# A change to a kernel

A Trainium2 kernel in raw Bass. Each change is traced through the code before it is run; then its result is given, and at the end why.

## The inputs

From the reference program:

~~~python
D_MODEL = 1024
BATCH = 1
SEQ = 256
DEPTH = 1
N_META = 16
EPS = 1e-6
BLOCK = 128
D_RNN = D_MODEL
RG_BLOCKS = 8
RG_BS = D_RNN // RG_BLOCKS
CONV_W = 4
RG_C = 8.0
MLA_HEADS = 16
Q_LORA = 384
KV_LORA = 256
QK_NOPE = 64
QK_ROPE = 32
V_DIM = 64
ROPE_BASE = 10000.0
PEER_HEADS = 8
PEER_NKEYS = 128
PEER_EXPERTS = PEER_NKEYS * PEER_NKEYS
PEER_QDIM = 256
PEER_TOPK = 16
IN_SIZES = (D_RNN, D_RNN, Q_LORA, KV_LORA, QK_ROPE, D_MODEL, D_MODEL)
IN_SPLITS = tuple(int(s) for s in np.cumsum(IN_SIZES)[:-1])
D_IN = int(sum(IN_SIZES))
DEPTH_2 = 2
N_A_LAYERS = DEPTH_2 // 2
N_B_LAYERS = DEPTH_2 - N_A_LAYERS
D_FF = ((8 * D_MODEL // 3) + 127) // 128 * 128
CONV_WIDTH = 31
HEAD_DIM = 128
N_HEADS = D_MODEL // HEAD_DIM
MOBA_BLOCK = 256
MOBA_TOPK = 3
Q_CHUNK = 32
RMS_EPS = 1e-6
LN_EPS = 1e-5
MACARON_WEIGHT = 0.5
NEG_INF = -1e30
_drawn_inputs = setup_inputs
def setup_inputs(seed=0):
    out = dict(first_inputs(seed))
    for name, value in second_inputs(seed + 1).items():
        if name != "x":
            out[name + "_2"] = value
    return out
def setup_inputs(seed=0):
    import zlib
    import numpy as np
    out = dict(_drawn_inputs(seed))
    spreads = {}
    factors = {'norm1_g': 3.36,
     'rg_ba': 8.0,
     'rg_bx': 6.246,
     'q_norm_g': 6.457,
     'kv_norm_g': 6.664,
     'final_g': 4.05,
     'ffn_norm_post_2': 3.606,
     'mix_norm_pre_2': 3.025,
     'mix_norm_post_2': 2.845,
     'conv_ln_b_2': 2.671,
     'kv_norm_2': 4.657,
     'norm2_g': 5.156,
     'conv_b_in_2': 4.89,
     'conv_b_dw_2': 3.556}
    for name, (base, spread) in spreads.items():
        noise = np.random.default_rng([zlib.crc32(name.encode()), seed]).standard_normal(out[name].shape)
        drawn = base * np.exp(spread * noise) if base else spread * noise
        out[name] = __import__('jax').numpy.asarray(drawn.astype(out[name].dtype))
    for name, factor in factors.items():
        out[name] = (out[name] * factor).astype(out[name].dtype)
    return out
~~~

## The kernel

This version passes the check below. Parts that the changes do not touch are left out, as marked.

~~~python
from contextlib import ExitStack
import numpy as np
import concourse.bass as bass
from concourse import mybir
F32 = mybir.dt.float32
F32R = mybir.dt.float32r
BF16 = mybir.dt.bfloat16
U32 = mybir.dt.uint32
ALU = mybir.AluOpType
ACT = mybir.ActivationFunctionType
AX = mybir.AxisListType.X
P = 128
D = 1024
DT = D // P
META = 16
SEQ = 256
T = META + SEQ
# ... lines 18 to 22 left out
PH, NK, TOPK = 8, 128, 16
# ... lines 24 to 27 left out
TAPS = 31
CHUNK = 8 * P
RING = 3
AHEAD = 2
LOWEST = -3.0e38
VEC = {}
_at = 0
# ... lines 35 to 41 stand in the diff
STAGES = [("xr", 8), ("ckv", 2), ("kr", 1), ("cq", 3), ("gr", 8), ("grnn", 6), ("uq", 6), ("grnn6", 1), ("uk", 2),
          ("grnn7", 1), ("uv", 2), ("gatt", 8), ("wro", 8), ("wao", 8), ("wout", 8), ("wq", 16),
          ("u", NK), ("v", NK), ("ffn0", 3 * MT), ("cin", 16), ("cout", 8), ("ffn1", 3 * MT),
          ("ffn2", 3 * MT), ("k2", 8), ("v2", 8), ("qo", 16), ("ffn3", 3 * MT)]
BASE = {}
_at = 0
for _name, _n in STAGES:
    BASE[_name] = _at
# ... lines 50 to 58 left out
def build(nc, stream, vecs, rows_in, taps_in, rgw, h0_in, tokens_in, keys_in, rope_in, mask_in, dist_in, iota_in, ident_in,
          out):
    ctx = ExitStack()
    with ctx:
        def sb(name, shape, dt=F32):
            return ctx.enter_context(nc.sbuf_tensor(name, shape, dt))
        sems = {}
        def sem(name):
            if name not in sems:
                sems[name] = ctx.enter_context(nc.semaphore(name))
            return sems[name]
# ... lines 70 to 75 left out
        arena = sb("arena", [P, NK * SEQ])
        vec = sb("vec", [P, NVEC])
# ... lines 78 to 90 left out
        sums = ctx.enter_context(nc.psum_tensor("sums", [P, 512], F32))
        wide = ctx.enter_context(nc.psum_tensor("wide", [P, 4, 512], F32))
# ... lines 93 to 97 left out
        def ar(at, n, nt):
            return arena[:, at:at + nt * n].rearrange("p (t n) -> p t n", n=n)
# ... lines 100 to 126 left out
        SQ = NK * SEQ - 2 * W
        XN = NK * SEQ - W
        assert o <= SQ
        sq = lambda n, nt=DT: ar(SQ, n, nt)
# ... lines 131 to 151 left out
        E2 = arena[:, TK + 3840:TK + 4096]
        TKG = arena[:, TK + 4096:TK + 4352]
        gsum = arena[:, TK + 4352:TK + 4368]
        eqb = arena[:, 31232:31744].bitcast(BF16)
# ... lines 156 to 175 stand in the diff
        KTMP = arena[:, XN:XN + T]
        HF = ar(16384, SEQ, DT)
        z = ar(XN, 512, 4)
        hn = arena[:, XN:XN + 2 * D].rearrange("p (t n) -> p t n", n=D)
        squares_of = ar(SQ, 512, 4)
        ROW_AT = [None, 0, 1024, 14336, 15360, 0, 1024]
        rows_of = [zone[:, 0:D]] + [arena[:, at:at + D] for at in ROW_AT[1:]]
# ... lines 183 to 207 left out
        hh = xt(small, SEQ, 2)
        hl = small[:, 512:1024].rearrange("p (t n) -> p t n", n=SEQ)
        ch = xt(small, SEQ, 3)
        cl = small[:, 768:1536].rearrange("p (t n) -> p t n", n=SEQ)
        def v_(name, i):
            return vec[:, VEC[name] + i:VEC[name] + i + 1]
# ... lines 214 to 240 left out
        XHT, XLT = halves(T)
        XHS, XLS = halves(SEQ)
# ... lines 243 to 258 left out
        NEXT = ["n2", "pre0", "mixpre0", "pre1", "pre2", "kv2", "pre3", None]
        SPLIT = dict(n2=0, pre0=1, mixpre0=2, pre1=3, pre2=4, kv2=5, mixpre1=6, pre3=7)
        GAIN = dict(n2=("norm2", 0), pre0=("pre", 0), mixpre0=("mixpre", 0), pre1=("pre", 8), pre2=("pre", 16),
# ... lines 262 to 269 stand in the diff
            return x[:, t, half * 512:half * 512 + 512]
        def turned_into(k):
            return wide[:, (0, 2, 1, 3)[k // 2], (k % 2) * SEQ:(k % 2) * SEQ + SEQ]
# ... lines 273 to 279 left out
        GO, EV, READ, OUTS, tally = {}, {}, {}, [], {"A": 0, "V": 0}
        for name, k, who in [("xr", 8, "A"), ("ckv", 2, "A"), ("kr", 1, "V"), ("cq", 3, "A"), ("gr", 8, "A"),
# ... lines 282 to 287 left out
            for m in range(k):
                by = who[m % len(who)]
# ... lines 290 to 294 left out
        def output_ready(stage, n, k):
            if k * (n + 1) % 8 == 0:
                return used, BASE[stage] + k * (n + 1) // 8
            return sem(stage + "_done"), n + 1 - sum(k * (m + 1) % 8 == 0 for m in range(n))
# ... lines 299 to 304 stand in the diff
            half = DT * T // 2
            for n in range(2):
                sp.dma_start(arena[:, n * half:(n + 1) * half], h0_in[:, n * half:(n + 1) * half]).then_inc(sem(f"tokens{n}"), 16)
# ... lines 308 to 310 left out
            sp.dma_start(vec[:, :], vecs).then_inc(sem("vectors"), 16)
# ... lines 312 to 328 left out
            for n, (t, half) in enumerate(NEW_ORDER):
                sp.wait_ge(sem("h_new"), 4 * 7 + n + 1)
# ... lines 331 to 335 left out
        def _(act):
            def split(c, at=None):
                if at is None:
                    if c >= NCHUNK:
                        return
                    at, turns = c, c // RING + 1
                else:
                    turns = (at - c % RING) // RING + 1 if isinstance(at, int) else at
                act.wait_ge(landed[c % RING], 16 * turns)
                if c >= RING:
                    act.wait_ge(used, at - RING + 1)
                act.activation(whi[:, c % RING, :], raw[:, c % RING, :], ACT.Copy).then_inc(hi_done, 1)
            def split_loop(c, i, step):
                act.wait_ge(landed[c % RING], 16 * (c // RING + 1) + 16 * (step // RING) * i)
                act.wait_ge(used, c - RING + 1 + step * i)
                act.activation(whi[:, c % RING, :], raw[:, c % RING, :], ACT.Copy).then_inc(hi_done, 1)
            def do_norm(name, split_later=False, each=None):
                q = norms[name]
                for k in range(q.nt):
# ... lines 355 to 358 left out
                    act.activation(q.squares[:, k, :], q.src[:, k, :], ACT.Square).then_inc(sem("squares"), 1)
# ... lines 360 to 362 left out
            def norm_root(name):
                q = norms[name]
                act.wait_ge(sem("sumsq"), q.index + 1)
# ... lines 366 to 370 left out
            def bound(B):
# ... lines 372 to 391 left out
                for k in range(DT):
                    if k % 2 == 0:
                        act.wait_ge(sem("turned"), 4 * B + k // 2 + 1)
                    act.activation(XHS[:, k, :], turned_into(k), ACT.Copy, scale=gain(k)).then_inc(sem("in_hi"), 1)
# ... lines 396 to 401 left out
                if name == "kv2":
                    for p in range(4):
                        act.wait_ge(sem("in_lo"), DT * SPLIT["kv2"] + 2 * p + 2)
                        act.activation(HF[:, 2 * p:2 * p + 2, :].rearrange("p t n -> p (t n)"),
                                       wide[:, (0, 2, 1, 3)[p], :], ACT.Copy).then_inc(sem("kept"), 1)
# ... lines 407 to 411 left out
            def do_xsplit(name):
                q = norms[name]
                for k in range(q.nt):
                    act.wait_ge(q.made, q.full + k + 1)
                    act.activation(q.hi[:, k, 0:q.n], q.view[:, k, :], ACT.Copy).then_inc(sem("x_hi"), 1)
            def lin(stage, fn, n=SEQ, between=None):
                b = BASE[stage]
                for k in range(COUNT[stage]):
                    split(b + k + AHEAD)
                    act.wait_ge(used, b + k + 1)
                    fn(k, bank(stage, k)[:, 0:n]).then_inc(READ[stage], 1)
                    if between is not None:
                        between(k)
# ... lines 425 to 433 left out
            act.activation(n1_root, sums[:, 0:3], ACT.Sqrt, bias=epst, scale=1.0 / D).then_inc(sem("rms"), 1)
# ... lines 435 to 590 left out
            for k in range(16):
# ... lines 592 to 594 left out
                if k < 2:
                    act.activation(QP[:, k, :], bank("wq", k)[:, 0:SEQ], ACT.Copy).then_inc(OUTS[GO["wq"] + k][0], 1)
                else:
                    if k >= 4:
                        act.wait_ge(*OUTS[GO["wq"] + k - 2])
                    act.activation(low_gate[:, k % 2, :], bank("wq", k)[:, SEQ:2 * SEQ], ACT.Copy).then_inc(sem("wq_low"), 1)
            for g in range(8):
                act.wait_ge(sem("sc_done"), g + 1)
                act.activation(SC[:, g, :], bank("sc", g)[:, :], ACT.Copy).then_inc(READ["sc"], 1)
            b, e = BASE["u"], EV["u"]
            def gelu(c, j, at, cnt):
                act.wait_ge(used, cnt)
                act.activation(Sg[:, bass.ds(at, 1), :], bank("u", j)[:, 0:SEQ],
                               ACT.Gelu_apprx_tanh).then_inc(READ["u"], 1)
# ... lines 609 to 617 left out
            def gelu_to_tmp(j, step):
                act.wait_ge(used, b + j + 1 + step)
                act.wait_ge(sem("chunk_gated"), j - TMP + 1 + step)
                act.activation(gelu_tmp[j % 2], bank("u", j)[:, 0:SEQ], ACT.Gelu_apprx_tanh).then_inc(READ["u"], 1)
# ... lines 622 to 641 left out
            def coef_hi(j, at, cnt):
                if cnt is not None:
                    act.wait_ge(used, cnt)
                act.activation(ch[:, j % 3, :], Sg[:, bass.ds(at, 1), :], ACT.Copy).then_inc(sem("coef_hi"), 1)
# ... lines 646 to 662 left out
            def ffn(f):
# ... lines 664 to 667 left out
                def low_out(dst, m, bank_, at_used, name):
                    act.wait_ge(used, at_used)
                    act.activation(dst[:, m % 2, :], acc[bank_][:, SEQ:2 * SEQ], ACT.Copy).then_inc(sem(name), 1)
                def h_hi(m, cnt, at_used):
# ... lines 672 to 674 left out
                    act.activation(hh[:, m % 2, :], hfull[:, m % 2, :], ACT.Copy).then_inc(sem("h_hi"), 1)
# ... lines 676 to 702 left out
                    step(k, None)
                split(b + 3 * MT - 1 + 2)
                bound((2, 4, 5, 7)[f])
# ... lines 706 to 752 stand in the diff
            act.wait_ge(sem("ln_var"), 1)
            act.activation(ln[:, 6:8], ln[:, 4:6], ACT.Sqrt, bias=tiny[:, 1:2]).then_inc(sem("ln_rms"), 1)
            preload(ACT.Silu)
            q = norms["conv"]
            for k in range(DT):
                act.wait_ge(sem("ln_x"), k + 1)
                act.activation(xn(SEQ)[:, k, :], UC[:, k, :], ACT.Silu, bias=v_("ln_b", k),
                               scale=v_("ln_g", k)).then_inc(sem("x_full"), 1)
                act.wait_ge(q.made, q.full + k + 1)
                act.activation(q.hi[:, k, :], xn(SEQ)[:, k, :], ACT.Copy).then_inc(sem("x_hi"), 1)
# ... lines 763 to 772 left out
            for k in range(1, 8):
                split(BASE["k2"] + k + AHEAD)
                if k >= 2:
# ... lines 776 to 778 left out
                    act.activation(low_gate[:, k % 2, :], bank("k2", k)[:, SEQ:2 * SEQ], ACT.Copy).then_inc(sem("k2_low"), 1)
            act.activation(tiny[:, 61:62], tiny[:, 60:61], ACT.Exp)
            def for_queries(k):
                act.wait_ge(sem("kept"), 4)
                act.wait_ge(used, BASE["v2"] + k + 1)
                act.activation(XHS[:, k, :], HF[:, k, :], ACT.Copy, scale=v_("mixpre", 8 + k)).then_inc(sem("in_hi"), 1)
# ... lines 785 to 790 left out
            for t in range(2):
                act.activation(V2[:, t, :], wide[:, 2 * t:2 * t + 2, :], ACT.Copy, scale=in_inv[:, t:t + 1]).then_inc(sem("v2"), 1)
# ... lines 793 to 796 left out
        def _(dve):
            chain = sem("dve_chain")
            links = [0]
            def link(ins):
                links[0] += 1
                ins.then_inc(chain, 1)
                dve.wait_ge(chain, links[0])
            V = nc.vector
            def split(c):
                if c >= NCHUNK:
                    return
                dve.wait_ge(hi_done, c + 1)
                V.tensor_tensor(wlo[:, c % RING, :], raw[:, c % RING, :], whi[:, c % RING, :].bitcast(F32),
                                ALU.subtract).then_inc(lo_done, 1)
# ... lines 811 to 823 left out
            def norm_x(name):
                q = norms[name]
                dve.wait_ge(sem("rms"), q.index + 1)
# ... lines 827 to 836 left out
            def bound(B):
                w2 = WEIGHT[B] ** -2
                def add_rows(r):
                    t, half = PIECES[r]
                    dve.wait_ge(*rows_ready(B, r))
                    V.scalar_tensor_tensor(out=piece(htok, t, half), in0=wide[:, r, :], scalar=0.5 if B == 0 else 1.0,
                                           in1=piece(htok, t, half), op0=ALU.mult, op1=ALU.add).then_inc(sem("summed"), 1)
                def half_of(t):
                    dve.wait_ge(sem("out_sq"), 4 * B + 2 * t + 1)
                    V.tensor_scalar(out_ss[:, 2 * t:2 * t + 1], out_ss[:, 2 * t:2 * t + 1], w2 / D, w2 * EPS, ALU.mult,
                                    ALU.add).then_inc(sem("out_half"), 1)
# ... lines 848 to 855 left out
                def new_rows(t, half):
# ... lines 857 to 862 left out
                    else:
                        dve.wait_ge(sem("with_row"), 4 * (B - 2) + NEW_ORDER.index((t, half)) + 1)
                        ins = V.scalar_tensor_tensor(out=piece(htok, t, half), in0=z[:, r, :], scalar=inv,
                                                     in1=piece(htok, t, half), op0=ALU.mult, op1=ALU.add)
                    ins.then_inc(sem("h_new"), 1)
# ... lines 868 to 871 left out
                if B > 0:
                    dve.wait_ge(sem(f"row{B - 1}"), 16)
# ... lines 874 to 1036 left out
                    V.tensor_copy(K1[0:64, 2 * j + 1, :], m[64:128, 0:T]).then_inc(outputs_read["V"], 1)
# ... lines 1038 to 1275 left out
            def gate_chunk(j, at, groups):
                dve.wait_ge(READ["u"], EV["u"] + at + 1)
# ... lines 1278 to 1317 left out
            def ffn(f):
# ... lines 1319 to 1323 left out
                def gate_sum(m, g3, cnt, low):
                    dve.wait_ge(sem("low_gate"), low)
                    V.tensor_tensor(sgate[:, m % 2, :], acc[g3][:, 0:SEQ], low_gate[:, m % 2, :], ALU.add).then_inc(sem("gate_read"), 1)
                    dve.wait_ge(sem("gate_read"), low)
                    V.tensor_tensor(sgate[:, m % 2, :], sgate[:, m % 2, :], rstd[:, 0:SEQ], ALU.mult).then_inc(sem("gate_scaled"), 1)
                def h_sum(m, u3, cnt, low):
# ... lines 1330 to 1332 left out
                    V.tensor_tensor(hfull[:, m % 2, :], acc[u3][:, 0:SEQ], low_up[:, m % 2, :], ALU.add).then_inc(sem("up_read"), 1)
                    dve.wait_ge(sem("silu_scaled"), cnt)
                    dve.wait_ge(sem("up_read"), low)
                    V.tensor_tensor(hfull[:, m % 2, :], hfull[:, m % 2, :], sgate[:, m % 2, :], ALU.mult).then_inc(sem("h_full"), 1)
# ... lines 1337 to 1340 left out
                def h_full(m, u3, at_used, cnt, then_split=None):
# ... lines 1342 to 1345 left out
                    V.tensor_tensor(hfull[:, m % 2, :], sgate[:, m % 2, :], acc[u3][:, 0:SEQ], ALU.mult).then_inc(sem("h_full"), 1)
# ... lines 1347 to 1377 left out
                    step(1, i)
                    step(2, i)
                for k in range(2 * n + 1, MT - 1):
# ... lines 1381 to 1386 stand in the diff
            def tap(k, s):
                if s == 0:
                    dve.wait_ge(sem("conv_in"), k + 1)
                    ins = V.tensor_scalar(UC[:, k, :], UP[:, k, 0:SEQ], v_("w_dw", k), v_("b_dw", k), ALU.mult, ALU.add)
                else:
                    dve.wait_ge(chain, chained[k])
                    ins = V.scalar_tensor_tensor(out=UC[:, k, :], in0=UP[:, k, s:s + SEQ], scalar=v_("w_dw", 8 * s + k),
                                                 in1=UC[:, k, :], op0=ALU.mult, op1=ALU.add)
                if s < TAPS - 1:
                    ins.then_inc(chain, 1)
                    links[0] += 1
# ... lines 1398 to 1410 stand in the diff
                if k == 1:
# ... lines 1412 to 1417 stand in the diff
                    V.tensor_tensor(sgate[:, j % 2, :], bank("cin", k)[:, 0:SEQ], rstd[:, 0:SEQ],
                                    ALU.mult).then_inc(sem("cgate_scaled"), 1)
                    V.tensor_tensor(hfull[:, j % 2, :], bank("cin", k - 1)[:, 0:SEQ], rstd[:, 0:SEQ],
# ... lines 1421 to 1456 stand in the diff
            V.scalar_tensor_tensor(out=ln[:, 4:6], in0=sums[:, 2:4], scalar=1.0 / D, in1=ln[:, 2:4], op0=ALU.mult,
                                   op1=ALU.subtract).then_inc(sem("ln_var"), 1)
# ... lines 1459 to 1461 left out
            for k in range(DT):
# ... lines 1463 to 1467 left out
                V.tensor_tensor(UC[:, k, :], UC[:, k, :], acc[2][:, 0:SEQ], ALU.subtract).then_inc(sem("ln_x"), 1)
# ... lines 1469 to 1479 left out
            for k in range(8):
# ... lines 1481 to 1485 left out
                if k > 0:
                    for m in ([0, 1] if k == 1 else [k]):
                        if m < 2:
                            dve.wait_ge(used, BASE["k2"] + m + 1)
                            V.tensor_tensor(K2[:, m, :], bank("k2", m)[:, 0:SEQ], rstd[:, 0:SEQ], ALU.mult).then_inc(READ["k2"], 1)
                            continue
                        dve.wait_ge(sem("k2_low"), m - 1)
                        V.tensor_tensor(K2[:, m, :], bank("k2", m)[:, 0:SEQ], low_gate[:, m % 2, :], ALU.add).then_inc(READ["k2"], 1)
# ... lines 1494 to 1508 left out
        def _(pe):
            mm = nc.tensor.matmul
# ... lines 1511 to 1543 left out
            def first_pair(c, dst0, dst1, hi, hi0, lo, lo0, xh=XHS, xl=XLS, B=None):
                def high(ks):
                    for k in ks:
                        pe.wait_ge(hi, hi0 + k + 1)
# ... lines 1548 to 1551 left out
                def low(ks, end):
                    for n, dst in enumerate((dst0, dst1)):
                        for k in ks:
                            if n == 0:
                                pe.wait_ge(lo, lo0 + k + 1)
# ... lines 1557 to 1570 left out
            def in_spread(B):
                pe.wait_ge(sem("in_recip"), B)
                for h in range(2):
                    ins = mm(sums[:, SEQ + h * P:SEQ + (h + 1) * P], in_inv[:, h:h + 1].to_broadcast([P, P]),
                             ident[:, :], start=True, stop=True)
                ins.then_inc(sem("in_rb"), 1)
# ... lines 1577 to 1583 stand in the diff
                src = hn if B == 0 else htok
                for p in (2 * half, 2 * half + 1):
                    pe.wait_ge(sem("h_new"), 4 * B + 2 * (p // 2) + 2)
                    for k in (2 * p, 2 * p + 1):
                        for t in range(2):
# ... lines 1589 to 1595 stand in the diff
                        free(stage, k)
                    if name in PAIRED:
                        made = sem("x_hi"), norms[name].splits, sem("x_lo"), norms[name].splits
                    else:
                        made = sem("in_hi"), DT * SPLIT[name], sem("in_lo"), DT * SPLIT[name]
                    hi, lo = (XHT, XLT) if name == "n1" else (XHS, XLS)
                    first_pair(b, bank(stage, 0)[:, 0:n], bank(stage, 1)[:, 0:n], *made, hi, lo,
                               NEXT.index(name) if name in NEXT else None)
                    q, first = N(), 2
                    q.hi, q.lo, q.n, name = hi, lo, n, None
                else:
                    q = norms[name]
                for k in range(first, COUNT[stage]):
                    pe.wait_ge(lo_done, b + k + 1)
                    free(stage, k)
                    if stage in ("wq", "k2"):
                        wide_chunk(bank(stage, k), b + k, (lambda: in_spread(5)) if stage == "k2" and k == 2 else None)
                        continue
# ... lines 1614 to 1619 stand in the diff
            def tokens_out(stage, name, outs, widths, biased=False):
                if name in SPLIT:
                    q = N()
# ... lines 1623 to 1682 left out
            for g in range(2):
                for k in range(DT):
# ... lines 1685 to 1687 left out
                    mm(bank("rg", m)[:, 0:T], rg[:, g, k, :], XC[:, k, :], start=True, stop=True).then_inc(sem("rg_done"), 1)
# ... lines 1689 to 1767 left out
            for p in range(18):
                if p < 16:
# ... lines 1770 to 1773 left out
                    hi, lo = (n1.hi[:, :, META:T], n1.lo[:, :, META:T]) if p < 8 else (XHS, XLS)
# ... lines 1775 to 1870 left out
            def u_chunk(j, at_lo, at_read, halfway=None):
                pe.wait_ge(lo_done, at_lo)
                pe.wait_ge(READ["u"], at_read)
# ... lines 1874 to 1916 left out
            def v_chunk(j, at_lo, at_coef, first=False, last=False):
                pe.wait_ge(lo_done, at_lo)
                pe.wait_ge(sem("coef_lo"), at_coef)
                rows_out(b + j, ch[:, j % 3, :], cl[:, j % 3, :], first, last).then_inc(used, 1)
# ... lines 1921 to 1928 left out
            def ffn(f):
# ... lines 1930 to 1939 left out
                def down(c, k, at, cnt, first=False, last=False):
                    pe.wait_ge(lo_done, at + 1)
                    pe.wait_ge(sem("h_lo"), cnt)
                    rows_out(c, hh[:, k % 2, :], hl[:, k % 2, :], first, last).then_inc(used, 1)
# ... lines 1944 to 1955 left out
                with pe.Fori(0, 10) as i:
                    step(1, i)
                    step(2, i)
# ... lines 1959 to 1978 stand in the diff
                        ins = mm(sums[:, at + h:at + h + 1], y[:, h * P:(h + 1) * P], ones[:, 0:1],
                                 start=first and at + h == 0, stop=end, skip_group_check=True)
                return ins
# ... lines 1982 to 1999 stand in the diff
                mm(wide[:, 2 * t + half, :], pick[0:96, :], bias_parts[0:96, half * 512:half * 512 + 512], start=True, stop=False,
                   skip_group_check=True)
# ... lines 2002 to 2019 left out
        def _(pool):
# ... lines 2021 to 2040 left out
            pool.dma_start(rows_of[0], rows_in[0]).then_inc(sem("row0"), 16)
            pool.wait_ge(used, BASE["v"] + 56)
            pool.dma_start(bias, rows_in[7]).then_inc(sem("bias"), 16)
            turns = [0]
            def in_turn(ins):
                turns[0] += 1
                ins.then_inc(sem("pool_turn"), 1)
                pool.wait_ge(sem("pool_turn"), turns[0])
# ... lines 2049 to 2056 left out
            in_turn(pool.tensor_copy(bias_parts[64:96, :], bias_rest[64:96, :]))
            in_turn(pool.tensor_tensor(bias_rest[64:96, :], bias_rest[64:96, :], bias_parts[64:96, :], ALU.subtract))
            pool.tensor_copy(bias_parts[64:96, :], bias_rest[64:96, :]).then_inc(sem("bias_parts"), 1)
# ... lines 2060 to 2079 stand in the diff
def _small_tiles(w):
    k, n = w.shape
    t = w.reshape(k // P, P, n // P, P).transpose(2, 0, 1, 3).reshape(-1, P, P)
# ... lines 2083 to 2085 left out
def _layout(x, meta_tokens, norm1_g, w_in, conv_w, conv_b, rg_wa, rg_ba, rg_wx, rg_bx, rg_lambda,
# ... lines 2087 to 2125 left out
    for name, n in STAGES:
        stream[BASE[name]:BASE[name] + n] = parts[name]
    vecs = np.concatenate([_columns(np.ascontiguousarray(v).reshape(-1)) for v in (
# ... lines 2129 to 2145 stand in the diff
    keys = np.concatenate([peer_keys1[0].T, peer_keys2[0].T], axis=1)
    half = ROPE // 2
    inv = np.power(f(10000.0), -np.arange(half, dtype=f) * f(2.0 / ROPE)).astype(f)
# ... lines 2149 to 2174 left out
~~~

## The check

Each version is built for the chip and then run in the instruction-level simulator with its race detector on. The run must end, and the outputs must be finite and agree with the reference within bounds. A version can fail by a data race, a semaphore race, a deadlock, NaN or inf, wrong values, a read of memory that it has not written, or a refusal by the build. The simulator fills memory that was never written with NaN and refuses most reads of bytes that still belong to an earlier tile.

## Change 1, to the kernel above

~~~diff
--- before.py
+++ after.py
@@ -35,7 +35,7 @@
 for _name, _n in [("norm1", 8), ("conv_w", 32), ("conv_b", 8), ("ba", 8), ("bx", 8), ("lam", 8),
                   ("qn", 3), ("kvn", 2), ("norm2", 8), ("final", 8), ("pre", 32), ("post", 32),
                   ("mixpre", 16), ("mixpost", 16), ("b_in", 16), ("w_dw", 8 * TAPS), ("b_dw", 8),
-                  ("ln_g", 8), ("ln_b", 8), ("b_out", 8), ("kv2", 8), ("b_dw2", 10)]:
+                  ("ln_g", 8), ("ln_b", 8), ("b_out", 8), ("kv2", 8), ("b_dw2", 2)]:
     VEC[_name] = _at
     _at += _n
 NVEC = _at
@@ -156,20 +156,27 @@
         low_gate, low_up = ar(4096, SEQ, 2), ar(4608, SEQ, 2)
         sgate = ar(2048, SEQ, 2)
         hfull = ar(2560, SEQ, 2)
-        UP = ar(4096, SEQ + TAPS - 1, DT)
+        UP = ar(4096, SEQ + TAPS + 1, DT)
         UC = ar(4096 + 2304, SEQ, DT)
         Q2 = ar(4096, SEQ, DT)
         K2 = ar(6144, SEQ, DT)
         V2 = ar(8192, D, 2)
         DIST = ar(11264, SEQ, 2)
-        DW_DVE, DW_PE = (0, 1, 2), (3, 4, 5, 6, 7)
+        DW_DVE, DW_QUADS = (0, 1), (2, 3, 4, 5, 6)
         U = SEQ + TAPS - 1
         OVER = 16
-        DIAG = arena[:, 16384:16384 + 10240].rearrange("p (n g m c) -> p n g m c", n=5, g=2, m=8)
+        QW, QN = 284, SEQ + 12
+        DIAG = arena[:, 16384:16384 + 5120].rearrange("p (n g m c) -> p n g m c", n=5, g=4, m=2)
+        DIAG7 = arena[:, 21504:21504 + 2048].rearrange("p (g m c) -> p g m c", g=2, m=8)
         parts_of = ar(XN, SEQ, 4)
-        def doubled(n, g):
-            at = 8448 + n * 2 * U if n < 4 else 11776
-            return arena[:, at + g * U:at + (g + 1) * U]
+        def doubled(g):
+            return arena[:, 11776 + g * U:11776 + (g + 1) * U]
+        def quads(k):
+            return ar(8448 + k % 2 * 4 * QW, QW, 4)
+        def staged(k):
+            return ar(23552 + k % 2 * 4 * QN, QN, 4)
+        def joined(k):
+            return ar(25728 + k % 2 * 4 * SEQ, SEQ, 4)
         def conv_bank(q):
             return acc[(GO["cin"] + 16 + q) % RING]
         ln = tiny[:, 16:32]
@@ -262,8 +269,8 @@
                     kv2=("kv2", 0), mixpre1=("mixpre", 8), pre3=("pre", 24))
         PIECES = [(0, 0), (0, 1), (1, 0), (1, 1)]
         NEW_ORDER = [(0, 0), (1, 0), (0, 1), (1, 1)]
-        LN_ORDER = [("dw_joined", 2, 3), ("dw_joined", 4, 4), ("dw_joined", 6, 5), ("dw_dve", 1, 0),
-                    ("dw_joined", 8, 6), ("dw_dve", 2, 1), ("dw_dve", 3, 2), ("dw_joined", 10, 7)]
+        LN_ORDER = [("dw_joined", 1, 2), ("dw_joined", 2, 3), ("dw_joined", 3, 4), ("dw_joined", 4, 5),
+                    ("dw_dve", 1, 0), ("dw_dve", 2, 1), ("dw_joined", 6, 6), ("dw_joined", 7, 7)]
         ln_x_sum = ar(XN + 4 * SEQ, SEQ, 1)[:, 0, :]
         ln_sq_sum = sq(SEQ)[:, 0, :]
         def piece(x, t, half):
@@ -299,6 +306,8 @@
         used, hi_done, lo_done = sem("chunk_used"), sem("w_hi"), sem("w_lo")
         landed = [sem(f"landed{i}") for i in range(RING)]
         park = nc.dram_tensor("park", [P, DT * SEQ], F32).ap()
+        tiles_d = nc.dram_tensor("tiles_d", [5, P, U + 2], F32).ap()
+        offsets_d = nc.dram_tensor("offsets_d", [5, P, 4 * QN], F32).ap()
         block = ctx.enter_context(nc.Block())
         @block.sync
         def _(sp):
@@ -706,47 +715,48 @@
             ffn(0)
             b = BASE["cin"]
             in_root(2, None)
-            def double(k):
-                n = DW_PE.index(k)
-                act.wait_ge(sem("conv_in"), k + 1)
-                for g in range(2):
-                    c = slice(64 * g, 64 * g + 64)
-                    act.activation(doubled(n, g)[0:64, :], UP[c, k, :], ACT.Copy).then_inc(sem("doubled"), 1)
-                    act.activation(doubled(n, g)[64:128, 0:U - 1], UP[c, k, 1:U], ACT.Copy).then_inc(sem("doubled"), 1)
+            def double(g):
+                act.wait_ge(sem("conv_in"), 8)
+                c = slice(64 * g, 64 * g + 64)
+                act.activation(doubled(g)[0:64, :], UP[c, 7, 0:U], ACT.Copy).then_inc(sem("doubled"), 1)
+                act.activation(doubled(g)[64:128, 0:U - 1], UP[c, 7, 1:U], ACT.Copy).then_inc(sem("doubled"), 1)
+            def stage_out(k):
+                if k >= 4:
+                    act.wait_ge(sem("offsets_out"), 16 * (k - 3))
+                for g in range(4):
+                    act.wait_ge(sem("dw_pe"), 4 * (k - 2) + g + 1)
+                    act.activation(staged(k)[:, g, :], wide[:, g, 0:QN], ACT.Copy).then_inc(sem("staged"), 1)
+            def square(n):
+                by, count, k = LN_ORDER[n]
+                act.wait_ge(sem(by), count)
+                act.activation(sq(SEQ)[:, k, :], UC[:, k, :], ACT.Square).then_inc(sem("csq"), 1)
             for k in range(16):
                 if k > 0:
                     split(b + k + AHEAD)
                 if k == 1:
                     preload(ACT.Sigmoid)
+                if k in (9, 11, 13, 15):
+                    stage_out((k - 5) // 2)
+                if k in (12, 14):
+                    square((k - 12) // 2)
                 if k % 2:
                     j = k // 2
                     act.wait_ge(sem("cgate_scaled"), j + 1)
                     act.activation(sgate[:, j % 2, :], sgate[:, j % 2, :], ACT.Sigmoid,
                                    bias=v_("b_in", 8 + j)).then_inc(sem("cgate"), 1)
-                    if j - 1 in DW_PE:
-                        double(j - 1)
-            double(7)
-            def part(q):
-                act.wait_ge(sem("dw_pe"), q + 1)
-                if q >= 4:
-                    act.wait_ge(sem("dw_joined"), q - 3)
-                act.activation(parts_of[0:64, q % 4, :], conv_bank(q)[64:128, OVER:OVER + SEQ], ACT.Copy).then_inc(sem("dw_part"), 1)
-            def square(n):
-                by, count, k = LN_ORDER[n]
-                act.wait_ge(sem(by), count)
-                act.activation(sq(SEQ)[:, k, :], UC[:, k, :], ACT.Square).then_inc(sem("csq"), 1)
-            for n in range(3):
-                part(2 * n)
-                part(2 * n + 1)
-                square(n)
+            def part(g):
+                act.wait_ge(sem("dw_pe"), 20 + g + 1)
+                act.activation(parts_of[0:64, g, :], conv_bank(g)[64:128, OVER:OVER + SEQ], ACT.Copy).then_inc(sem("dw_part"), 1)
+            double(0)
+            stage_out(6)
+            double(1)
+            square(2)
+            split(BASE["cout"] + AHEAD)
             square(3)
-            split(BASE["cout"] + AHEAD)
-            part(6)
-            part(7)
+            part(0)
             square(4)
-            part(8)
             square(5)
-            part(9)
+            part(1)
             square(6)
             square(7)
             preload(ACT.Sqrt)
@@ -1381,6 +1391,7 @@
                     step(k, None)
                 bound((2, 4, 5, 7)[f])
             ffn(0)
+            V.memset(UP[:, :, U:U + 2], 0.0)
             link(V.memset(UP[:, :, 0:TAPS - 1], 0.0))
             b = BASE["cin"]
             chained = {}
@@ -1398,13 +1409,25 @@
                     chained[k] = links[0]
                 else:
                     ins.then_inc(sem("dw_dve"), 1)
-            def join(q):
-                n, g = q // 2, q % 2
-                dve.wait_ge(sem("dw_pe"), q + 1)
-                dve.wait_ge(sem("dw_part"), q + 1)
-                V.scalar_tensor_tensor(out=UC[64 * g:64 * g + 64, DW_PE[n], :], in0=conv_bank(q)[0:64, 0:SEQ],
-                                       scalar=vec[0:64, VEC["b_dw2"] + q:VEC["b_dw2"] + q + 1], in1=parts_of[0:64, q % 4, :],
+            def join(k):
+                x = joined(k)
+                dve.wait_ge(sem(f"joined{k % 2}"), k // 2 * 64)
+                V.scalar_tensor_tensor(out=UC[:, k, :], in0=x[:, 0, :], scalar=v_("b_dw", k), in1=x[:, 1, :],
+                                       op0=ALU.add, op1=ALU.add)
+                link(V.tensor_tensor(x[:, 2, :], x[:, 2, :], x[:, 3, :], ALU.add))
+                V.tensor_tensor(UC[:, k, :], UC[:, k, :], x[:, 2, :], ALU.add).then_inc(sem("dw_joined"), 1)
+            def join7(g):
+                dve.wait_ge(sem("dw_pe"), 20 + g + 1)
+                dve.wait_ge(sem("dw_part"), g + 1)
+                V.scalar_tensor_tensor(out=UC[64 * g:64 * g + 64, 7, :], in0=conv_bank(g)[0:64, 0:SEQ],
+                                       scalar=vec[0:64, VEC["b_dw2"] + g:VEC["b_dw2"] + g + 1], in1=parts_of[0:64, g, :],
                                        op0=ALU.add, op1=ALU.add).then_inc(sem("dw_joined"), 1)
+            tap_order = [(0, s) for s in range(4)]
+            for s in range(TAPS):
+                tap_order += [(1, s)] + ([(0, s + 4)] if s + 4 < TAPS else [])
+            def take_taps(lo, hi):
+                for n in range(lo, min(hi, len(tap_order))):
+                    tap(*tap_order[n])
             for k in range(16):
                 if k == 0:
                     in_inverse(2)
@@ -1412,6 +1435,8 @@
                     in_rstd(2)
                 if k > 0:
                     split(b + k + AHEAD)
+                if k in (11, 13, 15):
+                    join((k - 7) // 2)
                 if k % 2:
                     j = k // 2
                     dve.wait_ge(used, b + k + 1)
@@ -1421,36 +1446,25 @@
                                     ALU.mult).then_inc(READ["cin"], 1)
                     dve.wait_ge(READ["cin"], EV["cin"] + j + 1)
                     dve.wait_ge(sem("cgate"), j + 1)
-                    V.scalar_tensor_tensor(out=UP[:, j, TAPS - 1:], in0=hfull[:, j % 2, :],
+                    V.scalar_tensor_tensor(out=UP[:, j, TAPS - 1:U], in0=hfull[:, j % 2, :],
                                            scalar=v_("b_in", j), in1=sgate[:, j % 2, :], op0=ALU.add,
                                            op1=ALU.mult).then_inc(sem("conv_in"), 1)
-                for n in range(2 * (k - 6), 2 * (k - 5)) if k >= 6 else ():
-                    tap(DW_DVE[n % 3], n // 3)
-            for i in range(12):
-                tap(0, 7 + 2 * i)
-                tap(1, 7 + i)
-                tap(0, 8 + 2 * i)
-                tap(2, 6 + i)
-                if i in (2, 6, 11):
-                    q = {2: 0, 6: 2, 11: 4}[i]
-                    join(q)
-                    join(q + 1)
-            for i in range(12):
-                tap(1, 19 + i)
-                tap(2, 18 + i)
-                if i == 5:
-                    join(6)
-                    join(7)
-                if i == 9:
-                    join(8)
-            tap(2, TAPS - 1)
-            for n, k in ((5, 1), (6, 2), (4, 6)):
+                if 2 <= k <= 8:
+                    take_taps(2 * (k - 2), 2 * (k - 1))
+                if k >= 9:
+                    take_taps(14 + 5 * (k - 9), 14 + 5 * (k - 8))
+            take_taps(49, 55)
+            join(5)
+            take_taps(55, 62)
+            join7(0)
+            for n, k in ((6, 1), (4, 5)):
                 link(V.tensor_tensor(ln_x_sum, UC[:, 0, :] if k == 1 else ln_x_sum, UC[:, k, :], ALU.add))
-                dve.wait_ge(sem("csq"), max(n, 4) + 1)
+                dve.wait_ge(sem("csq"), max(n, 5))
                 V.tensor_tensor(ln_sq_sum, ln_sq_sum, sq(SEQ)[:, k, :], ALU.add).then_inc(sem("ln_added"), 1)
-                dve.wait_ge(sem("ln_added"), {1: 1, 2: 2, 6: 3}[k])
-            join(9)
+                dve.wait_ge(sem("ln_added"), {1: 1, 5: 2}[k])
             split(BASE["cout"] + AHEAD)
+            join(6)
+            join7(1)
             dve.wait_ge(sem("ln_sums"), 1)
             link(V.tensor_scalar(ln[:, 0:2], sums[:, 0:2], 1.0 / D, None, ALU.mult))
             link(V.tensor_tensor(ln[:, 2:4], ln[:, 0:2], ln[:, 0:2], ALU.mult))
@@ -1577,7 +1591,10 @@
             def bound(B):
                 if NEXT[B] is None:
                     return
-                for _ in range(46):
+                if B == 4:
+                    for _ in range(4):
+                        mm(sums[:, 0:P], hh[:, 0, 0:P], hl[:, 0, 0:P], start=True, stop=True)
+                for _ in range(42 if B == 4 else 46):
                     mm(sums[:, 0:P], iotab[:, :], iotab[:, :], start=True, stop=True)
                 turn_half(B, 0)
             def turn_half(B, half):
@@ -1589,7 +1606,7 @@
                             ins = nc.tensor.transpose(turned_into(k)[:, t * P:(t + 1) * P], src[:, t, k * P:(k + 1) * P],
                                                       ident[:, :])
                     ins.then_inc(sem("turned"), 1)
-            def lin(stage, name, n=SEQ, after_pair=None):
+            def lin(stage, name, n=SEQ, after_pair=None, behind=None):
                 b, first = BASE[stage], 0
                 if name in SPLIT or name in PAIRED and stage in ("xr", "wao"):
                     for k in range(2):
@@ -1614,6 +1631,8 @@
                     chunk_out(bank(stage, k)[:, 0:n], b + k, q.hi[:, :, q.n - n:q.n], q.lo[:, :, q.n - n:q.n],
                               name if k == 0 else None,
                               (lambda: in_spread(after_pair)) if k == 2 and after_pair == 2 else None).then_inc(used, 1)
+                    if behind is not None and k in behind:
+                        quad_taps(behind[k])
                     if k == 0 and after_pair == ("cq", "ckv"):
                         do_norm("cq")
                         do_norm("ckv")
@@ -1959,20 +1978,24 @@
                 down(b + 3 * MT - 1, MT - 1, b + 3 * MT - 1, mb + MT, last=True)
                 bound((2, 4, 5, 7)[f])
             ffn(0)
-            lin("cin", "mixpre0", after_pair=2)
-            def taps(n):
-                pe.wait_ge(sem(f"taps{n}"), 16 * 4)
-                pe.wait_ge(sem("doubled"), 4 * n + 4)
-                for g in range(2):
-                    q = 2 * n + g
-                    if q < 3:
-                        pe.wait_ge(READ["cin"], EV["cin"] + (DT - 1 if q == 0 else DT))
-                    else:
-                        pe.wait_ge(sem("dw_joined"), q - 2)
-                    for m in range(8):
-                        ins = mm(conv_bank(q)[:, 0:SEQ + OVER], DIAG[:, n, g, m, :], doubled(n, g)[:, 2 * m:2 * m + SEQ + OVER],
-                                 start=m == 0, stop=m == 7)
+            def quad_taps(k):
+                pe.wait_ge(sem("taps"), 14 * 16)
+                pe.wait_ge(sem(f"quads{k % 2}"), k // 2 * 64)
+                for g in range(4):
+                    if k > 2:
+                        pe.wait_ge(sem("staged"), 4 * (k - 3) + g + 1)
+                    for m in range(2):
+                        ins = mm(wide[:, g, 0:QN], DIAG[:, k - 2, g, m, :], quads(k)[:, g, 16 * m:16 * m + QN],
+                                 start=m == 0, stop=m == 1)
                     ins.then_inc(sem("dw_pe"), 1)
+            lin("cin", "mixpre0", after_pair=2, behind={8: 2, 10: 3, 12: 4, 14: 5, 15: 6})
+            def taps7(g):
+                pe.wait_ge(READ["cin"], EV["cin"] + DT)
+                pe.wait_ge(sem("doubled"), 2 * g + 2)
+                for m in range(8):
+                    ins = mm(conv_bank(g)[:, 0:SEQ + OVER], DIAG7[:, g, m, :], doubled(g)[:, 2 * m:2 * m + SEQ + OVER],
+                             start=m == 0, stop=m == 7)
+                ins.then_inc(sem("dw_pe"), 1)
             def ln_sums(x, x2, first, end):
                 for at, y in ((0, x), (2, x2)):
                     for h in range(2):
@@ -1982,18 +2005,20 @@
             def turn_over(dst, n):
                 for _ in range(n):
                     mm(dst, iotab[:, :], iotab[:, :], start=True, stop=True)
-            for n in range(5):
-                taps(n)
-                if 1 <= n <= 3:
-                    k = LN_ORDER[n - 1][2]
-                    pe.wait_ge(sem("csq"), n)
-                    ln_sums(UC[:, k, :], sq(SEQ)[:, k, :], n == 1, False)
-            pe.wait_ge(sem("ln_added"), 3)
+            for n in range(2):
+                pe.wait_ge(sem("csq"), n + 1)
+                ln_sums(UC[:, n + 2, :], sq(SEQ)[:, n + 2, :], n == 0, False)
+                taps7(n)
+            pe.wait_ge(sem("csq"), 3)
+            ln_sums(UC[:, 4, :], sq(SEQ)[:, 4, :], False, False)
+            pe.wait_ge(sem("ln_added"), 2)
             ln_sums(ln_x_sum, ln_sq_sum, False, False)
+            pe.wait_ge(sem("staged"), 20)
             turn_over(wide[:, 3, 0:P], 8)
+            pe.wait_ge(sem("csq"), 7)
+            ln_sums(UC[:, 6, :], sq(SEQ)[:, 6, :], False, False)
             pe.wait_ge(sem("csq"), DT)
-            last = LN_ORDER[DT - 1][2]
-            ln_sums(UC[:, last, :], sq(SEQ)[:, last, :], False, True).then_inc(sem("ln_sums"), 1)
+            ln_sums(UC[:, 7, :], sq(SEQ)[:, 7, :], False, True).then_inc(sem("ln_sums"), 1)
             turn_over(wide[:, 3, 0:P], 4)
             pe.wait_ge(sem("bias_parts"), 1)
             for t, half in PIECES:
@@ -2060,20 +2085,46 @@
             pool.wait_ge(sem("bias_parts"), 1)
             pool.wait_ge(used, BASE["v"] + NK)
             pool.dma_start(rows_of[1], rows_in[1]).then_inc(sem("row1"), 16)
-            for n in range(5):
-                for g in range(2):
-                    in_turn(pool.memset(doubled(n, g)[64:128, U - 1:U], 0.0))
-            for n in range(20):
+            for g in range(2):
+                in_turn(pool.memset(doubled(g)[64:128, U - 1:U], 0.0))
+            for n in range(14):
                 pool.wait_ge(used, BASE["ffn0"] + 4 + 2 * n)
                 pool.dma_start(arena[:, 16384 + 512 * n:16896 + 512 * n],
-                               taps_in[:, 512 * n:512 * n + 512]).then_inc(sem(f"taps{n // 4}"), 16)
+                               taps_in[:, 512 * n:512 * n + 512]).then_inc(sem("taps"), 16)
             for n in range(2, 5):
                 pool.wait_ge(used, BASE["ffn0"] + 40 + 4 * n)
                 pool.dma_start(rows_of[n], rows_in[n]).then_inc(sem(f"row{n}"), 16)
             pool.dma_start(arena[:, 11264:11776], dist_in).then_inc(sem("dist"), 16)
-            for n, B in ((5, 2), (6, 3)):
-                pool.wait_ge(sem("h_new"), 4 * B + 4)
-                pool.dma_start(rows_of[n], rows_in[n]).then_inc(sem(f"row{n}"), 16)
+            pool.wait_ge(sem("h_new"), 4 * 2 + 4)
+            pool.dma_start(rows_of[5], rows_in[5]).then_inc(sem("row5"), 16)
+            def shifted_in(k):
+                pool.wait_ge(sem("conv_in"), k + 1)
+                pool.dma_start(tiles_d[k - 2], UP[:, k, :]).then_inc(sem("tile_out"), 16)
+                pool.wait_ge(sem("tile_out"), 16 * (k - 1))
+                if k >= 4:
+                    pool.wait_ge(sem("dw_pe"), 4 * (k - 3))
+                for s in range(4):
+                    by_group = bass.AP(tiles_d.tensor, (k - 2) * P * (U + 2) + s, [[U + 2, 32], [32 * (U + 2), 4], [1, QW]])
+                    pool.dma_start(quads(k)[32 * s:32 * s + 32, :, :], by_group).then_inc(sem(f"quads{k % 2}"), 16)
+            def offsets_in(k):
+                pool.wait_ge(sem("staged"), 4 * (k - 1))
+                pool.dma_start(offsets_d[k - 2], staged(k).rearrange("p g n -> p (g n)")).then_inc(sem("offsets_out"), 16)
+                pool.wait_ge(sem("offsets_out"), 16 * (k - 1))
+                if k >= 4:
+                    pool.wait_ge(sem("dw_joined"), k - 3)
+                for g in range(4):
+                    by_offset = bass.AP(offsets_d.tensor, (k - 2) * P * 4 * QN + g * QN,
+                                        [[4 * QN, 32], [32 * 4 * QN + 4, 4], [1, SEQ]])
+                    pool.dma_start(joined(k)[32 * g:32 * g + 32, :, :], by_offset).then_inc(sem(f"joined{k % 2}"), 16)
+            shifted_in(2)
+            shifted_in(3)
+            for k in (2, 3, 4):
+                offsets_in(k)
+                shifted_in(k + 2)
+            offsets_in(5)
+            offsets_in(6)
+            pool.wait_ge(sem("h_new"), 4 * 3 + 4)
+            pool.dma_start(rows_of[6], rows_in[6]).then_inc(sem("row6"), 16)
 def _tiles(w):
     k, n = w.shape
     return np.ascontiguousarray(w.reshape(k // P, P, n // P, P).transpose(2, 1, 0, 3)).reshape(n // P, P, k)
@@ -2129,17 +2180,21 @@
         norm1_g, conv_w, conv_b, rg_ba, rg_bx, rg_lambda, q_norm_g, kv_norm_g, norm2_g, final_g,
         ffn_norm_pre_2, ffn_norm_post_2, mix_norm_pre_2, mix_norm_post_2, conv_b_in_2, conv_w_dw_2,
         conv_b_dw_2, conv_ln_g_2, conv_ln_b_2, conv_b_out_2, kv_norm_2)]
-        + [np.tile(conv_b_dw_2[0].reshape(2 * DT, 64)[6:].T, (2, 1))], axis=1)
+        + [np.tile(conv_b_dw_2[0].reshape(2 * DT, 64)[14:].T, (2, 1))], axis=1)
     gains = [final_g, ffn_norm_post_2[0, 0], mix_norm_post_2[0], ffn_norm_post_2[0, 1], ffn_norm_post_2[1, 0],
              mix_norm_post_2[1], ffn_norm_post_2[1, 1], conv_b_out_2[0]]
     rows = np.stack([np.broadcast_to(g, (P, D)) for g in gains])
     dw = np.zeros((32, D), f)
     dw[:TAPS] = conv_w_dw_2[0]
-    dw = dw.reshape(2, 8, 2, DT, 2, 64)[:, :, :, 3:]
-    taps = np.zeros((2, 64, 5, 2, 8, 2, 64), f)
+    quads = np.zeros((4, 32, 5, 4, 2, 4, 32), f)
+    by_tap = dw.reshape(2, 4, 4, DT, 4, 32)[:, :, :, 2:7]
+    for c in range(32):
+        quads[:, c, :, :, :, :, c] = by_tap[..., c].transpose(2, 3, 4, 0, 1)
+    by_tap = dw.reshape(2, 8, 2, DT, 2, 64)[:, :, :, 7]
+    doubles = np.zeros((2, 64, 2, 8, 2, 64), f)
     for c in range(64):
-        taps[:, c, :, :, :, :, c] = dw[..., c].transpose(2, 3, 4, 1, 0)
-    taps = taps.reshape(P, 10240)
+        doubles[:, c, :, :, :, c] = by_tap[..., c].transpose(2, 3, 1, 0)
+    taps = np.concatenate([quads.reshape(P, 5120), doubles.reshape(P, 2048)], axis=1)
     tokens = x[0].reshape(2, P, D).transpose(1, 0, 2).reshape(P, 2 * D)
     h0 = np.concatenate([meta_tokens, x[0]], axis=0).T.reshape(DT, P, T).transpose(1, 0, 2).reshape(P, DT * T)
     rgw = np.stack([rg_wa[0], rg_wx[0]]).transpose(2, 0, 1, 3).reshape(P, 2 * DT * P)
~~~

### Trace

1. Hunks in order.
- `b_dw2` has 2 columns.
- `UP` rows are 288 wide. DVE keeps tiles 0 and 1, the PE quad path takes 2 to 6, and tile 7 stays on the doubled path. New views are `DIAG`, `DIAG7`, `doubled(g)`, `quads`, `staged` and `joined`.
- `LN_ORDER` is re-ranked, and DRAM tensors `tiles_d` and `offsets_d` appear.
- ACT gets `stage_out`, new places for `square`, and two `part` and two `double` calls.
- DVE gets a pad memset, `join`, `join7`, `tap_order`, `take_taps`, and a shorter `ln_x_sum` loop.
- PE gets dummy matmuls on `hh`/`hl` at B == 4, `quad_taps` behind cin chunks, `taps7`, and a new sum order.
- Pool gets 14 tap DMAs on one semaphore, `shifted_in`, `offsets_in`, and a later row 6.
- The host builds `quads` and `doubles`.

2. Places in the arena. `UP` is 4096..6400 and meets `UC` at 6400..8448. `quads` is 8448..10720, and `DIST` starts at 11264. `doubled` is 11776..12348. `DIAG` is 16384..21504 and `DIAG7` runs to 23552, which is 14 × 512 columns. `staged` is 23552..25696 and `joined` is 25728..27776. No two of these overlap. The value of `W` and the place of `bias` are left out, so distances to those stay open.

3. Host layout against the matmul. With tap = 16m+4b+s, `by_tap[..., c]` is (m,b,s,n,g), and transposing by (2,3,4,0,1) gives (s,n,g,m,b), which matches `quads[:, c, :, :, :, :, c]`. Output row 32b+c at x sums w[16m+4b+s]·tile[x+16m+s]. The second DMA reads row 32b+c at x+4b through the step `32 * 4 * QN + 4`. The sum over b is the 31-tap filter. For tile 7, (a,m,s,g) transposed by (2,3,1,0) is (s,g,m,a), as `DIAG7` expects. The bias rows `[14:]` are tile 7's two halves. The values agree.

4. Bounds. `quads` reads tile columns up to 283+3 = 286, inside 288. Columns 286 and 287 come from `V.memset(UP[:, :, U:U + 2], 0.0)`. `joined` reads up to 255+12 = 267 of 268. The quad moving slice ends at 16+268 = 284. `doubled` reads up to 14+272 = 286, whose last column in rows 64 to 127 is the Pool memset, ordered before PE by `in_turn` and then `taps`. Every byte has a writer.

5. DMA semaphores. `tile_out` has one DMA in flight, waited at 16, 32 and so on. `quads{k%2}` is waited at 64, 64, 128, 128, 192, with four DMAs a round. Round 4 begins only after `dw_pe` ≥ 4, by which time PE has passed its wait of 64. `taps` is waited at its full total of 224. `joined{k%2}` round 4 waits `dw_joined` ≥ 1, after `join(2)` passed. Each of these waits asks for the complete sum of what is in flight.

6. Does the pipeline deadlock? ACT k=9 waits for quad 2, behind PE chunk 8, which needs `conv_in` ≥ 3 from DVE k=5. ACT k=11 waits for quad 3, behind chunk 10. DVE k=11 `join(2)` needs `staged` ≥ 4, made at ACT k=9. Pool `shifted_in(4)` needs `conv_in` ≥ 5 from DVE k=9, and `offsets_in(3)` needs `staged` ≥ 8 from ACT k=11. ACT k=12 `square(0)` needs `join(2)`. ACT k=13 and 15 follow the same way, with `offsets_out` at 16 and 32. The last are quad 6 behind chunk 14+1, `stage_out(6)` and `join(6)`. No cycle shows.

7. PSUM. `wide[:, g, 0:QN]` is rewritten only after `staged` ≥ 4(k-3)+g+1, and `turn_over(wide[:, 3, ...])` waits `staged` ≥ 20. The `turned_into` data was consumed before cin chunk 2. `conv_bank(0)` and `conv_bank(1)` both wait `EV["cin"] + DT`. `dw_pe` counts 20 and then 21 and 22, which `part` and `join7` ask for. The quad banks are ordered.

8. The B == 4 dummies read `hh` and `hl` slot 0 after the last down. The next write to them depends on later `used` counts. The allocation of `small` is left out, but both operands already feed matmuls through `rows_out`.

9. DVE taps. `tap_order` has 4+31+27 = 62 entries. k=2..8 takes 0..14, k=9..15 takes 14..49, then 49..55 and 55..62. (0,30) is entry 57, and entries 58..61 are (1,27) to (1,30). In `join`, the first write of `UC[:, k, :]` is followed by a `link` before the third instruction reads it, so that wait stands behind the write.

10. Does each later DVE read of `UC` have a wait covering its writer? `UC[:, 0, :]` was finished at entry 57, and (1,28) waits on the chain value of (1,27), which is later, so it is covered. `UC[:, 1, :]` is finished by `tap(1, 30)`, entry 61. With s = 30 it takes `ins.then_inc(sem("dw_dve"), 1)`, with no chain increment. Next is `join7(0)`, then `link(V.tensor_tensor(ln_x_sum, UC[:, 0, :] ..., UC[:, k, :], ALU.add))` with k = 1. The `link` wait comes after its own instruction, and the `csq` wait comes after the add.

11. Could the waits in `join7(0)` cover it indirectly? `dw_pe` ≥ 21 comes from `taps7(0)`, which follows `csq` ≥ 1, `doubled` ≥ 2 and the cin reads; none needs `dw_dve`. `dw_part` ≥ 1 comes from ACT `part(0)`, placed after `square(3)`, whose wait is `dw_joined` ≥ 4, raised by `join(5)` before taps 55..61. `square(5)`, the one waiting `dw_dve` ≥ 2, comes after `part(0)`. Nothing orders `tap(1, 30)` before the add.

12. Was it covered before? The removed code ended with `tap(1, 30)`, `tap(2, 29)`, `tap(2, 30)`. The last waited on the chain increment of `tap(2, 29)`, which followed `tap(1, 30)`. The add of `UC[:, 2, :]` stood behind `ln_added` ≥ 1. Removing tile 2 from DVE removed that cover.

13. Does DVE order suffice? The Trainium skill's Vector page says the drain does not make a same-engine read-after-write safe, and that a semaphore or one intervening DVE op removed the staleness it measured. `join7(0)` is such an op, so silicon would probably give right sums. The race detector, however, asks for an ordering, and every printed dependent pair on one engine has one.

14. Other reads: `UC[:, 5, :]` was written by `join(5)`, followed by tap chain waits. `csq` ≥ 6 covers squares 0 and 1. PE sums tiles 2, 3, 4, then 0+1+5, then 6 and 7, each once.

15. Weighing: values, bounds, counts and liveness close. The one opening is `UC[:, 1, :]`, written by `tap(1, 30)` and read by the first `ln_x_sum` add with no wait between. It is present on every schedule, and the detector would report it as a data race. What remains uncertain is whether the detector accepts in-order DVE execution with one instruction between.

Verdict before the run: it fails with a data race (chance of passing: 30 in 100).

### Result

The version failed with a data race.

~~~text
RaceCondition: Single-core race (core 0)
READ(arena) without proper synchronization with prior op WRITE(arena) which is DVE instruction #1764, but this READ is only synchronized with DVE instructions through #1763.
Prior Instruction I-5190 : DVE TensorScalarPtr wait:S[dve_chain]>=399 out=[dt.float32@arena_set+6656:[[32768, 128], [1, 256]]] in=[dt.float32@arena_set+4414:[[32768, 128], [1, 256]], dt.float32@vec_set+446:[[495, 128], [1, 1]], dt.float32@arena_set+6656:[[32768, 128], [1, 256]]] op0=AluOpType.mult reverse0=False op1=AluOpType.add reverse1=False apply_transpose=False is_tensor_scalar_addr=False is_scalar_tensor_tensor=True is_tensor_tensor_scan=False negate_second_output=False  update:S[dw_dve]++1
Current Instruction I-5194 : DVE TensorTensor out=[dt.float32@arena_set+31616:[[32768, 128], [1, 256]]] in=[dt.float32@arena_set+6400:[[32768, 128], [1, 256]], dt.float32@arena_set+6656:[[32768, 128], [1, 256]]] op=AluOpType.add  update:S[dve_chain]++1
~~~

## Trying a fix

Steps 10 and 11 found this. I-5190 is `tap(1, 30)`: it writes `UC[:, 1, :]` at arena 6656 and raises `dw_dve`. I-5194, the first `ln_x_sum` add, reads 6656, synchronized only through DVE instruction #1763, one before writer #1764. A DVE wait on `dw_dve` must precede it.

~~~diff
--- before.py
+++ after.py
@@ -1458,4 +1458,5 @@
             take_taps(55, 62)
             join7(0)
+            dve.wait_ge(sem("dw_dve"), 2)
             for n, k in ((6, 1), (4, 5)):
                 link(V.tensor_tensor(ln_x_sum, UC[:, 0, :] if k == 1 else ln_x_sum, UC[:, k, :], ALU.add))
~~~

`dw_dve` rises once for `tap(0, 30)` and once for `tap(1, 30)`, both issued earlier on DVE, so a count of 2 covers both tiles and cannot deadlock. The wait adds no increment, so `square(4)` and `square(5)` keep their counts. `join(6)` and `join7(1)` are read only behind later waits. What remains is a second fault hidden behind this one, in left-out lines or in the later rows and HF reuse; that seems unlikely. Chance of passing: 85 in 100.

The patched version passed the check.

The run confirms that waiting for `dw_dve` ≥ 2 closes the reported race and that no further fault shows; it was not run on a chip. The patch cures the fault with one wait. By the code, the same wait placed before `join7(0)` would also order the pair, holding that join as well.

## Why change 1 failed

The checker's message sets the deciding rule: a same-engine read on DVE needs a wait that covers the write, or an explicit drain, between the two. Before the change, the wait in `tap(2, TAPS - 1)` gave that cover. The Trainium skill's Vector page says DRAIN alone is not enough, but measured that one intervening DVE op removes the staleness. `join7(0)` intervenes, so by that page likely only the checker objects.

The trace in hindsight. The verdict was right. Steps 10 and 11 decided it, and step 12 named the lost cover correctly.

Step 13 overreaches in "every printed dependent pair on one engine has one": `tap(1, 30)` and the first `ln_x_sum` add form a printed pair with none, as step 10 had found.

The recounts hold: 62 tap entries, 14 × 16 = 224, `quads` waits 64, 64, 128, 128, 192, and arena ends 10720, 12348, 23552, 25696, 27776.

Step 8 and the `turned_into` claim in step 7 rested on left-out lines; the patched version passed with both unchanged. The failing run settles step 15's doubt: the checker does not accept one intervening DVE instruction as an order.

To carry over. When a DVE instruction stream is reshuffled or loses a tile, find for each write, above all a final write that raises a different semaphore from the chain, the wait that covers it before its first same-engine read. A wait placed after the reading instruction, such as the one that its own `link` adds, does not count for that read; the `link` of an instruction between the write and the read does.
